# A change to a kernel

A Trainium2 kernel in raw Bass. Each change is traced through the code before it is run; then its result is given, and at the end why.

## The inputs

From the reference program:

~~~python
D_MODEL = 1024
BATCH = 1
SEQ = 256
DEPTH = 2
N_BRANCH = 4
MIX_W = 256
SGU_GROUPS = 4
SGU_CHUNK = 128
N_Q_HEADS = 4
N_KV_HEADS = 2
HEAD_DIM = 64
WINDOW = 128
ROT_DIM = HEAD_DIM // 4
ROPE_THETA = 500000.0
SHORT_CONV = 3
CONFORMER_CONV = 31
N_GROUPS = 4
EXPERTS_PER_GROUP = 4
N_EXPERTS = N_GROUPS * EXPERTS_PER_GROUP
TOP_K = 2
D_EXPERT = 256
EPS = 1e-6
IN_WIDTHS = (MIX_W, MIX_W,
             N_Q_HEADS * HEAD_DIM, N_KV_HEADS * HEAD_DIM, N_KV_HEADS * HEAD_DIM,
             MIX_W, MIX_W, MIX_W,
             MIX_W, MIX_W)
D_IN = sum(IN_WIDTHS)
kernel_name = 'hybrid_gated_branches_hier_moe'
_drawn_inputs = setup_inputs
def setup_inputs(seed: int = 0) -> dict:
    key = jax.random.key(seed)
    ks = jax.random.split(key, 32)
    L = DEPTH
    f32 = jnp.float32
    def nrm(k, shape, scale):
        return jax.random.normal(k, shape, dtype=f32) * scale
    def gain(k, shape):
        return 1.0 + nrm(k, shape, 0.02)
    return {
        'x': nrm(ks[0], (BATCH, SEQ, D_MODEL), 1.0),
        'positions': jnp.broadcast_to(jnp.arange(SEQ, dtype=jnp.int32)[None], (BATCH, SEQ)),
        'norm1_g': gain(ks[1], (L, D_MODEL)),
        'w_in': nrm(ks[2], (L, D_MODEL, D_IN), D_MODEL ** -0.5),
        'sgu_ln_g': gain(ks[3], (L, MIX_W)),
        'sgu_ln_b': nrm(ks[4], (L, MIX_W), 0.02),
        'sgu_w': nrm(ks[5], (L, SGU_GROUPS, SGU_CHUNK, SGU_CHUNK), SGU_CHUNK ** -0.5),
        'sgu_b': gain(ks[6], (L, SGU_GROUPS, SGU_CHUNK)),
        'q_norm_g': gain(ks[7], (L, HEAD_DIM)),
        'k_norm_g': gain(ks[8], (L, HEAD_DIM)),
        'sinks': nrm(ks[9], (L, N_Q_HEADS), 0.5),
        'conv3_w': nrm(ks[10], (L, SHORT_CONV, MIX_W), SHORT_CONV ** -0.5),
        'conv31_w': nrm(ks[11], (L, CONFORMER_CONV, MIX_W), CONFORMER_CONV ** -0.5),
        'conv31_b': nrm(ks[12], (L, MIX_W), 0.02),
        'cnorm_g': gain(ks[13], (L, MIX_W)),
        'cnorm_b': nrm(ks[14], (L, MIX_W), 0.02),
        'w_branch': nrm(ks[15], (L, N_BRANCH, MIX_W, D_MODEL), MIX_W ** -0.5),
        'w_gate': nrm(ks[16], (L, D_MODEL, N_BRANCH * D_MODEL), D_MODEL ** -0.5),
        'b_gate': nrm(ks[17], (L, N_BRANCH * D_MODEL), 0.02),
        'w_o': nrm(ks[18], (L, D_MODEL, D_MODEL), D_MODEL ** -0.5),
        'norm2_g': gain(ks[19], (L, D_MODEL)),
        'w_group': nrm(ks[20], (L, D_MODEL, N_GROUPS), D_MODEL ** -0.5),
        'b_group': nrm(ks[21], (L, N_GROUPS), 0.01),
        'w_expert': nrm(ks[22], (L, D_MODEL, N_EXPERTS), D_MODEL ** -0.5),
        'b_expert': nrm(ks[23], (L, N_EXPERTS), 0.01),
        'w_e_gate': nrm(ks[24], (L, N_EXPERTS, D_MODEL, D_EXPERT), D_MODEL ** -0.5),
        'w_e_up': nrm(ks[25], (L, N_EXPERTS, D_MODEL, D_EXPERT), D_MODEL ** -0.5),
        'w_e_down': nrm(ks[26], (L, N_EXPERTS, D_EXPERT, D_MODEL), D_EXPERT ** -0.5),
    }
def setup_inputs(seed=0):
    import zlib
    import numpy as np
    out = dict(_drawn_inputs(seed))
    spreads = {}
    factors = {'sgu_ln_g': 20.708,
     'sgu_ln_b': 13.836,
     'q_norm_g': 4.017,
     'k_norm_g': 6.623,
     'sinks': 69.518,
     'cnorm_g': 12.097,
     'cnorm_b': 12.986,
     'b_gate': 3.25,
     'b_group': 90.123,
     'b_expert': 20.924,
     'sgu_b': 5.951,
     'norm2_g': 3.518}
    for name, (base, spread) in spreads.items():
        noise = np.random.default_rng([zlib.crc32(name.encode()), seed]).standard_normal(out[name].shape)
        drawn = base * np.exp(spread * noise) if base else spread * noise
        out[name] = __import__('jax').numpy.asarray(drawn.astype(out[name].dtype))
    for name, factor in factors.items():
        out[name] = (out[name] * factor).astype(out[name].dtype)
    return out
~~~

## The kernel

This version passes the check below. Parts that the changes do not touch are left out, as marked.

~~~python
from contextlib import ExitStack
import numpy as np
import concourse.bass as bass
from concourse import mybir
F32 = mybir.dt.float32
F32R = mybir.dt.float32r
I32 = mybir.dt.int32
ALU = mybir.AluOpType
ACT = mybir.ActivationFunctionType
AX = mybir.AxisListType.X
P = 128
EPS = 1e-6
ROPE_THETA = 500000.0
NEG = -1.0e30
RAW = 4
PART = 4
UNIT = 2048
DMAS = 2
def trunk(nc, x_in, positions, norm1_g, w_in, sgu_ln_g, sgu_ln_b, sgu_w, sgu_b, q_norm_g, k_norm_g, sinks,
          conv3_w, conv31_w, conv31_b, cnorm_g, cnorm_b, w_branch, w_gate, b_gate, w_o,
          norm2_g, w_group, b_group, w_expert, b_expert, w_e_gate, w_e_up, w_e_down, out):
    DEPTH, D, D_IN = w_in.shape
    SEQ = x_in.shape[1]
    T = SEQ // P
    KT = D // P
    NBR, MIX = w_branch.shape[1], w_branch.shape[2]
    CT = MIX // P
    GS = sgu_w.shape[1]
    HD = q_norm_g.shape[1]
    NQ = sinks.shape[1]
    NKV = (D_IN - 7 * MIX - NQ * HD) // (2 * HD)
    NH = NQ + NKV
    ROT = HD // 4
    HALF = ROT // 2
    K3, K31 = conv3_w.shape[1], conv31_w.shape[1]
    NG = w_group.shape[2]
    NE = w_expert.shape[2]
    EPG = NE // NG
    F = w_e_gate.shape[3]
    FT = F // P
    NR = NG + NE
# ... lines 42 to 48 left out
    NA, NM = len(units_a), len(units_m)
    assert all(n % r == 0 for n in (NA, NM) for r in (RAW, PART))
    G0, Y0, O0 = 10, 26, 30
    GA = 6
    AHEAD = PART - 1
    def width(n, moe):
        kind, _, h = ("gu", 0, 0) if moe else units_a[n]
        return UNIT // 2 if kind == "in_last" or (kind == "out" and h == 1) else UNIT
    class At:
        def __init__(self, l, passes, moe):
            self.l, self.passes, self.moe = l, passes, moe
        def unit(self, n):
            return (self.l + 1) * NA + self.passes * NM + n if self.moe else self.l * NA + self.passes * NM + n
        def ring(self, n):
            return self.unit(n) + 1
        def slot(self, n, ring):
            return n % ring
        def landed(self, n):
            layers = self.l + 1 if self.moe else self.l
            return 16 * DMAS * (layers * (NA // RAW) + self.passes * (NM // RAW) + n // RAW + 1)
    with ExitStack() as ctx:
        def sb(name, shape, dt=F32):
            return ctx.enter_context(nc.sbuf_tensor(name, shape, dt))
        def sem(name):
            return ctx.enter_context(nc.semaphore(name))
# ... lines 74 to 79 left out
        xn = sb("xn", [P, T, KT, P])
# ... lines 81 to 88 left out
        bx = sb("bx", [P, CT, K3 - 1 + SEQ])
# ... lines 90 to 94 left out
        g2 = sb("g2", [P, KT])
# ... lines 96 to 102 left out
        NROW = K31 + 3 + K3
# ... lines 104 to 125 left out
        ssq = sb("ssq", [P, T])
        rstd = sb("rstd", [P, T])
        v_mu = sb("v_mu", [P, T])
# ... lines 129 to 135 left out
        def take(n):
            at_small[0] += n
            return small[:, at_small[0] - n:at_small[0]]
# ... lines 139 to 142 left out
        cwf = take(NG * 16).rearrange("p (g m) -> p g m", g=NG)
        cwt = take(2 * NG * EPG).rearrange("p (q e) -> p q e", e=EPG)
# ... lines 145 to 148 left out
        tab = sb("tab", [P, 3, 8], I32)
# ... lines 150 to 158 left out
        xg = flat_g[:, 0:4096].rearrange("p (k s) -> p k s", k=KT)
# ... lines 160 to 182 left out
        bank = [ctx.enter_context(nc.psum_tensor(f"bank{i}", [P, 512], F32)) for i in range(8)]
# ... lines 184 to 187 left out
        x_loaded, pos_loaded = sem("x_loaded"), sem("pos_loaded")
# ... lines 189 to 195 left out
        def S(name):
            if name not in names:
                names[name] = sem(name)
            return names[name]
        DVE_STEPS = 159
        class Steps:
            def __init__(self, eng, s):
                self.eng, self.s, self.n = eng, s, 0
                self.base = 0
            def at(self, base):
                self.base, self.n = base, 0
            def do(self, ins):
                ins.then_inc(self.s, 1)
                self.n += 1
                self.eng.wait_ge(self.s, self.base + self.n)
            def mark(self, ins):
                ins.then_inc(self.s, 1)
                self.n += 1
                return self.n
            def upto(self, n):
                self.eng.wait_ge(self.s, self.base + n)
        block = ctx.enter_context(nc.Block())
        @block.sync
        def _(sp):
            sp.dma_start(posi[:, :], positions[0].rearrange("(t p) -> p t", p=P),
                         allow_slow_non_contiguous=True).then_inc(pos_loaded, 16)
            for t in range(T):
                sp.dma_start(x[:, t, :], x_in[0, P * t:P * t + P, :]).then_inc(x_loaded, 16)
            def norm_gains(l):
                sp.dma_start(g1[:, :], norm1_g[l].rearrange("(p c) -> p c", c=KT)).then_inc(par_g, 16)
# ... lines 226 to 241 left out
            def row(w, l):
                return w[l].unsqueeze(0).to_broadcast([P, w.shape[1]])
            def router_parameters(l):
                sp.dma_start(wr[:, :, 0:NG], w_group[l].rearrange("(p c) e -> p c e", c=KT)).then_inc(par_r, 16)
                sp.dma_start(wr[:, :, NG:NR], w_expert[l].rearrange("(p c) e -> p c e", c=KT)).then_inc(par_r, 16)
                sp.dma_start(rb[0:NG, :], b_group[l].unsqueeze(1)).then_inc(par_r, 16)
                sp.dma_start(rb[NG:NR, :], b_expert[l].unsqueeze(1)).then_inc(par_r, 16)
                sp.dma_start(g2[:, :], norm2_g[l].rearrange("(p c) -> p c", c=KT)).then_inc(par_r, 16)
            def load(at, n, kind, i, h, l, e=None, table=False):
                slot = at.slot(n, RAW)
                sp.wait_ge(split_done, at.ring(n))
                if table:
                    sp.wait_ge(S("tab_ready"), l + 1)
                dst = raw[:, slot, :]
                for j in range(DMAS):
# ... lines 257 to 286 left out
            def first_units(at, l):
                for n in range(AHEAD):
                    load(at, n, *units_a[n], l)
# ... lines 290 to 294 left out
            with sp.Fori(0, DEPTH) as l:
# ... lines 296 to 304 left out
                with sp.Fori(NG - 1, npass) as p:
                    g = sp.value_load(tab[0:1, 0, bass.ds(p, 1)], min_val=0, max_val=NG - 1)
                    at = At(l, before + p, True)
                    for n, (kind, i, h) in enumerate(units_m):
                        load(at, n, kind, i, h, l, g * EPG + i)
                nxt = (l + 1) % DEPTH
                first_units(At(l + 1, before + npass, False), nxt)
                sp.wait_ge(S("x_mid"), 4 * (l + 1))
                norm_gains(nxt)
                mixer_parameters(nxt)
                sp.wait_ge(S("gp_hi"), before + l + 1)
                router_parameters(nxt)
            for t in range(T):
                sp.wait_ge(S("x_out"), 2 * T * DEPTH + 2 * t + 2)
                sp.dma_start(out[0, P * t:P * t + P, :], x[:, t, :]).then_inc(stored, 16)
            sp.wait_ge(par_a, 16 * 14 * (DEPTH + 1))
            sp.wait_ge(par_g, 16 * (DEPTH + 1))
            sp.wait_ge(par_r, 16 * 5 * (DEPTH + 1))
            sp.wait_ge(stored, 16 * T)
        @block.gpsimd
        def _(pool):
            k = [0]
            def step(ins):
                ins.then_inc(pool_consts, 1)
                k[0] += 1
                pool.wait_ge(pool_consts, k[0])
# ... lines 331 to 367 left out
            for half in range(2):
# ... lines 369 to 375 left out
                g.memset(mhalf[:, :], -0.5).then_inc(consts, 1)
            def power(ready, n, dst, src, width, done, l):
                pool.wait_ge(S(ready), l + 1)
                g.tensor_tensor(dst, src, mhalf[:, 0:width], ALU.pow).then_inc(S(done), 1)
            pool.wait_ge(consts, 2)
            with pool.Fori(0, DEPTH) as l:
                power("n1_ms", 0, rstd[:, :], ssq[:, :], T, "n1_rs", l)
                power("v_ms", 0, v_rs[:, :], v_ss[:, :], T, "v_rs_done", l)
                power("qk_ms", 0, qkrs[:, :], qkss[:, :], T * NH, "qk_rs", l)
                power("n2_ms", 0, rstd[:, :], ssq[:, :], T, "n2_rs", l)
            pool.drain()
        @block.scalar
        def _(act):
            a = nc.scalar
            def hi(at, n):
                slot = at.slot(n, RAW)
                act.wait_ge(landed[slot], at.landed(n))
                act.wait_ge(unit_used, at.ring(n))
                w = width(n, at.moe)
                a.activation(w_hi[:, at.slot(n, PART), 0:w], raw[:, slot, 0:w], ACT.Copy).then_inc(hi_done, 1)
            def used(at, n):
                act.wait_ge(unit_used, at.unit(n) + PART + 1)
            def scale_rows(l, n, t):
                act.wait_ge(S(n + "_rs"), l + 1)
                a.activation(xn[:, t, :, :], x[:, t, :].rearrange("q (p c) -> q c p", c=KT), ACT.Identity,
                             scale=rstd[:, t:t + 1]).then_inc(S(n + "_xa"), 1)
            act.wait_ge(S("angles"), 1)
            a.activation(cos_sin[:, :, :, :], rope[:, 0, 0:2, 0:2, :], ACT.Sin).then_inc(S("rope_ready"), 1)
            act.wait_ge(x_loaded, 16 * T)
            for n in range(AHEAD):
                hi(At(0, 0, False), n)
            act.wait_ge(S("tab_zero"), 1)
            with act.Fori(0, DEPTH) as l:
                before = act.value_load(tab[0:1, 0, 7:8], min_val=0, max_val=DEPTH * (NG + 1))
                at = At(l, before, False)
                for t in range(T):
                    act.wait_ge(S("x_out"), 2 * T * l + 2 * t + 2)
                    a.activation(xn[:, t, :, :].rearrange("p k s -> p (k s)"), x[:, t, :], ACT.Square,
                                 accum_out=ssq[:, t:t + 1]).then_inc(S("n1_ssq"), 1)
                scale_rows(l, "n1", 0)
                act.wait_ge(par_g, 16 * (l + 1))
                for k in range(KT):
# ... lines 418 to 448 left out
                def gate(b):
                    used(at, G0 + 2 * b + 1)
                    for t in range(T):
                        if b == 6 and t == 0:
                            act.wait_ge(S("o_done"), l + 1)
                        a.activation(gates[:, b, t, :], bank[(2 * b + t + 1) % 4][:, :],
                                     ACT.Sigmoid).then_inc(S("gates_done"), 1)
# ... lines 456 to 465 left out
                for t in range(T):
                    for h in range(NQ):
                        a.activation(sc[t][:, h, :], sc[t][:, h, :], ACT.Exp, bias=st[:, 1, t, h:h + 1],
                                     accum_out=st[:, 2, t, h:h + 1]).then_inc(S("exp_done"), 1)
                a.activation(st[:, 4, :, :].rearrange("p t h -> p (t h)"), st[:, 3, :, :].rearrange("p t h -> p (t h)"),
                             ACT.Exp).then_inc(S("exp_done"), 1)
# ... lines 472 to 495 left out
                a.activation(d_sig[:, :, :].rearrange("p c s -> p (c s)"), d_acc[:, :, :].rearrange("p c s -> p (c s)"),
                             ACT.Square).then_inc(S("dsq_done"), 1)
                hi(at, 27)
                gate(6)
# ... lines 500 to 523 left out
                for t in range(T):
                    act.wait_ge(S("x_mid"), 4 * l + 2 * t + 2)
                    a.activation(xn[:, t, :, :].rearrange("p k s -> p (k s)"), x[:, t, :], ACT.Square,
                                 accum_out=ssq[:, t:t + 1]).then_inc(S("n2_ssq"), 1)
                scale_rows(l, "n2", 0)
                act.wait_ge(par_r, 16 * 5 * (l + 1))
                for k in (0, 1, 4, 5):
                    act.wait_ge(S("n2_t"), 4 * l + k // 2 + 1)
                    a.activation(h32[:, k, :], bank[4 + k // 2][:, 256 * (k % 2):256 * (k % 2) + 256], ACT.Identity,
                                 scale=g2[:, k:k + 1]).then_inc(S("h32_act"), 1)
                for t in range(T):
                    if t == 0:
                        act.wait_ge(S("n2_xa"), l + 1)
                    else:
                        act.wait_ge(S("n2_xd"), l + 1)
                    a.activation(xt_hi[:, t, :, :], xn[:, t, :, :], ACT.Copy).then_inc(S("xt_hi_done"), 1)
                hi(at, 2)
                act.wait_ge(S("gd_done"), l + 1)
                a.activation(r4[:, 2, :, :].rearrange("p t g -> p (t g)"), r4[:, 1, :, :].rearrange("p t g -> p (t g)"),
                             ACT.Exp).then_inc(S("ge_done"), 1)
                for k in range(GA):
                    act.wait_ge(S("g_tp"), KT * l + k + 1)
                    a.activation(xg[:, k, :], bank[4 + k % 4][:, :], ACT.Identity,
                                 scale=g2[:, k:k + 1]).then_inc(S("g_act"), 1)
                    if k == 3:
                        act.wait_ge(S("dm_done"), l + 1)
                        a.activation(r1[:, 8, :], r1[:, 7, :], ACT.Exp).then_inc(S("x2_done"), 1)
                act.wait_ge(S("cmf_done"), l + 1)
                a.activation(cmr[:, :, 0:8], cmf[:, :, :], ACT.Copy).then_inc(S("cm_hi_done"), 1)
                act.wait_ge(S("tab_ready"), l + 1)
                act.wait_ge(S("g_dve"), (KT - GA) * (l + 1))
                act.wait_ge(S("g_act"), GA * (l + 1))
                a.activation(g_hi[:, :, :], xg[:, :, 0:P], ACT.Copy).then_inc(S("gp_hi"), 1)
                npass = act.value_load(tab[0:1, 0, 6:7], min_val=NG, max_val=NG + 1)
                with act.Fori(0, npass) as p:
                    tile = act.value_load(tab[0:1, 1, bass.ds(p + 1, 1)], min_val=0, max_val=NG - 1)
                    PP = before + p
                    at = At(l, PP, True)
                    def silu(e):
                        act.wait_ge(unit_used, at.unit((1, 3, 6, 9)[e]) + PART + 1)
                        a.activation(sil[:, e % 2, :], bank[6 + e % 2][:, 0:F], ACT.Silu).then_inc(S("sil_done"), 1)
                    def hidden(e):
                        act.wait_ge(S("hid_tp"), EPG * PP + e + 1)
                        a.activation(hd_hi[:, e % 2, :, :].rearrange("p f s -> p (f s)"), bank[6 + e % 2][:, 0:F],
                                     ACT.Copy).then_inc(S("hd_hi_done"), 1)
# ... lines 569 to 584 left out
                    silu(3)
                    a.activation(g_hi[:, :, :], xg[:, :, bass.ds(tile * P, P)], ACT.Copy).then_inc(S("gp_hi"), 1)
                    ahead = At(l, PP + 1, True)
                    hi(ahead, 0)
                    hidden(3)
                    hi(ahead, 1)
                    for h in range(2):
                        if h == 0:
                            act.wait_ge(S("y_bank"), PP + 1)
                        else:
                            used(at, 11)
                        a.activation(z_hi[:, 512 * h:512 * h + 512], bank[4 + h][:, :], ACT.Copy).then_inc(S("z_hi_done"), 1)
                    hi(ahead, 2)
        @block.vector
        def _(dve):
            v = nc.vector
            step = Steps(dve, dve_step)
            def lo(at, n):
                slot, part = at.slot(n, RAW), at.slot(n, PART)
                dve.wait_ge(hi_done, at.unit(n) + 1)
                w = width(n, at.moe)
                v.tensor_tensor(w_lo[:, part, 0:w], raw[:, slot, 0:w], w_hi[:, part, 0:w].bitcast(F32),
                                ALU.subtract).then_inc(split_done, 1)
            def bc(ap, shape, axis):
                return ap.unsqueeze(axis).to_broadcast(shape)
            v.memset(dpad[:, :, 0:K31 - 1], 0.0).then_inc(split_done, RAW)
            v.memset(bx[:, 0, 0:K3 - 1], 0.0).then_inc(unit_used, PART)
            v.memset(bx[:, 1, 0:K3 - 1], 0.0).then_inc(S("x_out"), 2 * T)
            step.do(v.memset(tab_f[:, :, :], 0.0))
            v.tensor_copy(tab[:, :, :], tab_f[:, :, :]).then_inc(S("tab_zero"), 1)
            dve.wait_ge(pos_loaded, 16)
            ang = rope[:, 0, 0:2, 0:2, :]
            cyc = rope[:, 1, 0:2, 0:2, :]
            posf = ssq
            step.do(v.tensor_copy(posf[:, :], posi[:, :]))
            inv = [float(np.float32(ROPE_THETA ** (-2.0 * j / ROT))) for j in range(HALF)]
            for j in range(HALF):
                step.do(v.tensor_scalar(ang[:, 1, :, j], posf[:, :], inv[j], None, ALU.mult))
            step.do(v.tensor_scalar(cyc[:, 1], ang[:, 1], float(np.float32(1 / (2 * np.pi))), None, ALU.mult))
            step.do(v.tensor_scalar(cyc[:, 0], cyc[:, 1], 0.25, None, ALU.add))
            big = float(1.5 * 2 ** 23)
            step.do(v.tensor_scalar(cyc, cyc, big, None, ALU.add))
            step.do(v.tensor_scalar(cyc, cyc, big, None, ALU.subtract))
            step.do(v.tensor_copy(ang[:, 0], ang[:, 1]))
# ... lines 629 to 639 left out
            n_first = step.n
            def rstd_input(l, n):
                dve.wait_ge(S(n + "_ssq"), T * (l + 1))
                v.tensor_scalar(ssq[:, :], ssq[:, :], 1.0 / D, EPS, ALU.mult, ALU.add).then_inc(S(n + "_ms"), 1)
            def scale_rows(l, n, t):
                dve.wait_ge(S(n + "_rs"), l + 1)
                v.tensor_scalar(xn[:, t, :, :], x[:, t, :].rearrange("q (p c) -> q c p", c=KT), rstd[:, t:t + 1], None,
                                ALU.mult).then_inc(S(n + "_xd"), 1)
            for n in range(AHEAD):
                lo(At(0, 0, False), n)
                if n < 2:
                    dve.wait_ge(pool_consts, 24 + 3 * n)
                    v.tensor_copy(bsel[:, 4 * n:4 * n + 4, :].rearrange("p b s -> p (b s)"),
                                  bsel_f[0:16, 0:512]).then_inc(S("bsel_copied"), 1)
            with dve.Fori(0, DEPTH) as l:
                before = dve.value_load(tab[0:1, 0, 7:8], min_val=0, max_val=DEPTH * (NG + 1))
                step.at(n_first + DVE_STEPS * l)
                at = At(l, before, False)
                rstd_input(l, "n1")
                scale_rows(l, "n1", 1)
                for k in range(KT):
                    dve.wait_ge(S("h_hi_done"), KT * l + 2 * (k // 2) + 2)
# ... lines 662 to 682 left out
                step.do(v.tensor_reduce(v_ss[:, :], v_sq, AX, ALU.add))
                v.tensor_scalar(v_ss[:, :], v_ss[:, :], 1.0 / MIX, EPS, ALU.mult, ALU.add).then_inc(S("v_ms"), 1)
                lo(at, 6)
                dve.wait_ge(S("v_rs_done"), l + 1)
# ... lines 687 to 694 left out
                step.do(v.tensor_reduce(qkss[:, :], qk[:, :, :, :].rearrange("p t h d -> p (t h) d"), AX, ALU.add))
                v.tensor_scalar(qkss[:, :], qkss[:, :], 1.0 / HD, EPS, ALU.mult, ALU.add).then_inc(S("qk_ms"), 1)
                lo(at, 8)
                lo(at, 9)
# ... lines 699 to 719 left out
                lo(at, 11)
                used = lambda n: dve.wait_ge(unit_used, at.unit(n) + PART + 1)
                used(7)
                dve.wait_ge(S("win_act"), 7 * l + 6)
# ... lines 724 to 776 left out
                step.do(v.tensor_tensor(st[:, 3, :, :], bc(snk[:, :], [P, T, NQ], 1), st[:, 0, :, :], ALU.subtract))
                v.tensor_scalar(st[:, 1, :, :], st[:, 0, :, :], -1.0, None, ALU.mult).then_inc(S("mx_done"), 1)
                lo(at, 16)
                lo(at, 17)
# ... lines 781 to 815 left out
                dve.wait_ge(S("dvar_done"), l + 1)
                v.tensor_scalar(dn[0], bank[5][:, 0:SEQ], 1.0 / MIX, EPS, ALU.mult, ALU.add).then_inc(S("dv_done"), 1)
                lo(at, 29)
                dve.wait_ge(S("dr0_done"), l + 1)
# ... lines 820 to 824 left out
                def conformer_low():
                    dve.wait_ge(S("y_hi_done"), 4 * (l + 1))
                    v.tensor_tensor(y_lo[:, 3, :], d_sig[:, :, :].rearrange("p c s -> p (c s)"),
                                    y_hi[:, 3, :].bitcast(F32), ALU.subtract).then_inc(S("y_lo_done"), 1)
                def merge(n):
                    dve.wait_ge(S("gates_done"), 16 * l + 4 * n + 4)
                    def add(i):
                        t, h = i // 2, i % 2
                        dst = merged[:, t, 512 * h:512 * h + 512]
                        dve.wait_ge(S("y_evac"), 16 * l + 4 * n + i + 1)
                        if n > 1:
                            dve.wait_ge(S("m_add"), 12 * l + 4 * (n - 2) + i + 1)
                        v.tensor_tensor(dst, dst, gates[:, 2 * n + h, t, :], ALU.add).then_inc(S("m_add"), 1)
# ... lines 838 to 857 left out
                for q in range(4):
                    dve.wait_ge(S("m_hi_done"), 4 * l + q + 1)
                    v.tensor_tensor(h_lo[:, 2 * q:2 * q + 2, :].rearrange("p k s -> p (k s)"), bank[q][:, :],
                                    h_hi[:, 2 * q:2 * q + 2, :].rearrange("p k s -> p (k s)").bitcast(F32),
                                    ALU.subtract).then_inc(S("m_lo_done"), 1)
                for n in range(31, NA):
                    lo(at, n)
                at_m = At(l, before, True)
                lo(at_m, 0)
                lo(at_m, 1)
                used(NA - 1)
                for i in range(4):
                    xs = x[:, i // 2, 512 * (i % 2):512 * (i % 2) + 512]
                    v.tensor_tensor(xs, bank[4 + i][:, :], xs, ALU.add).then_inc(S("x_mid"), 1)
                at = at_m
                rstd_input(l, "n2")
                scale_rows(l, "n2", 1)
                dve.wait_ge(par_r, 16 * 5 * (l + 1))
                for k in (2, 3, 6, 7):
# ... lines 877 to 884 left out
                dve.wait_ge(S("lt_done"), l + 1)
                v.tensor_scalar(lt[:, :], bank[0][0:NR, 0:SEQ], rb[:, 0:1], None, ALU.add).then_inc(S("lt_sb"), 1)
                dve.wait_ge(S("lg_tp"), l + 1)
                step.do(v.tensor_copy(lg[:, :, :], bank[1][:, 0:T * NR].rearrange("p (t r) -> p t r", t=T)))
# ... lines 889 to 892 left out
                def first_max(dst, val, m, i):
                    step.do(v.tensor_reduce(m, val, AX, ALU.max))
                    step.do(v.tensor_tensor(dst, val, b4(m), ALU.is_equal))
                    step.do(v.tensor_tensor(dst, dst, wi(0), ALU.mult))
                    step.do(v.tensor_reduce(r1[:, i, :], dst, AX, ALU.max))
                    step.do(v.tensor_tensor(dst, dst, b4(r1[:, i, :]), ALU.is_equal))
# ... lines 899 to 920 left out
                for t in range(T):
                    v.tensor_scalar(sel[:, t, :], iota[:, :], r1[:, 17, t:t + 1], None, ALU.is_equal).then_inc(S("sel_done"), 1)
                for t in range(T):
                    v.tensor_scalar(diag[:, t, :], ident[:, :], r1[:, 17, t:t + 1], None, ALU.mult).then_inc(S("diag_done"), 1)
                step.do(v.tensor_tensor(pr, el, bc(goh, [P, T, NG, EPG], 3), ALU.mult))
                ein, oh1, e2, oh2 = r4[:, 4], r4[:, 5], r4[:, 6], r4[:, 7]
# ... lines 927 to 953 left out
                step.do(v.tensor_reduce(tab_f[:, 0, 6:7], cnt[:, 1, :], AX, ALU.add))
                step.do(v.tensor_scalar(tab_f[:, 0, 6:7], tab_f[:, 0, 6:7], float(NG), None, ALU.add))
                step.do(v.tensor_tensor(tab_f[:, 0, 7:8], tab_f[:, 0, 7:8], tab_f[:, 0, 6:7], ALU.add))
                v.tensor_copy(tab[:, :, :], tab_f[:, :, :]).then_inc(S("tab_ready"), 1)
                dve.wait_ge(S("posb_done"), l + 1)
                step.do(v.tensor_copy(posb[:, :], bank[3][:, 0:SEQ]))
                dve.wait_ge(S("cw_done"), l + 1)
                step.do(v.tensor_copy(cwf[:, :, :], bank[0][:, 0:NG * 16].rearrange("p (g n) -> p g n", g=NG)))
                step.do(v.tensor_tensor(cwt[:, :, :].rearrange("p (m g) e -> p g m e", m=2),
                                        cwf[:, :, 0:8].rearrange("p g (m e) -> p g m e", m=2),
                                        cwf[:, :, 8:16].rearrange("p g (m e) -> p g m e", m=2), ALU.add))
                for k in range(GA, KT):
                    if k == KT - 1:
                        dve.wait_ge(S("tab_ready"), l + 1)
                    dve.wait_ge(S("g_tp"), KT * l + k + 1)
                    v.tensor_scalar(xg[:, k, :], bank[4 + k % 4][:, :], g2[:, k:k + 1], None, ALU.mult).then_inc(S("g_dve"), 1)
                assert step.n == DVE_STEPS, ("dve steps of a layer", step.n)
                npass = dve.value_load(tab[0:1, 0, 6:7], min_val=NG, max_val=NG + 1)
                dve.wait_ge(S("gp_hi"), before + l + 1)
                v.tensor_tensor(g_lo[:, :, :], xg[:, :, 0:P], g_hi[:, :, :].bitcast(F32), ALU.subtract).then_inc(S("gp_lo"), 1)
                v.memset(sel_t.bitcast(F32), 0.0).then_inc(S("selt_done"), 1)
                with dve.Fori(0, npass) as p:
                    tile = dve.value_load(tab[0:1, 1, bass.ds(p, 1)], min_val=0, max_val=NG - 1)
                    tile_next = dve.value_load(tab[0:1, 1, bass.ds(p + 1, 1)], min_val=0, max_val=NG - 1)
                    cw = dve.value_load(tab[0:1, 2, bass.ds(p, 1)], min_val=0, max_val=2 * NG - 1)
                    PP = before + p
                    at = At(l, PP, True)
                    cwf2 = cwt.rearrange("p q e -> p (q e)")
                    def hidden(e):
                        dve.wait_ge(S("sil_done"), EPG * PP + e + 1)
                        v.scalar_tensor_tensor(out=hid[:, e % 2, :], in0=sil[:, e % 2, :],
                                               scalar=cwf2[:, bass.ds(cw * EPG + e, 1)], in1=bank[6 + e % 2][:, F:2 * F],
                                               op0=ALU.mult, op1=ALU.mult).then_inc(S("hid_done"), 1)
                    def hidden_lo(e):
                        dve.wait_ge(S("hd_hi_done"), EPG * PP + e + 1)
                        v.tensor_tensor(hd_lo[:, e % 2, :, :].rearrange("p f s -> p (f s)"), bank[6 + e % 2][:, 0:F],
                                        hd_hi[:, e % 2, :, :].rearrange("p f s -> p (f s)").bitcast(F32),
                                        ALU.subtract).then_inc(S("hd_lo_done"), 1)
# ... lines 992 to 1021 left out
                    lo(ahead, 2)
                dve.wait_ge(S("scattered"), before + npass + l + 1)
                for i in range(4):
                    xs = x[:, i // 2, 512 * (i % 2):512 * (i % 2) + 512]
                    v.tensor_tensor(xs, bank[i][:, :], xs, ALU.add).then_inc(S("x_out"), 1)
                dve.wait_ge(S("x_out"), 2 * T * (l + 2))
        @block.tensor
        def _(pe):
            mm = nc.tensor.matmul
            tp = nc.tensor.transpose
            def ready(at, n):
                pe.wait_ge(split_done, at.unit(n) + RAW + 1)
            def three(ps, a2, b2, first, last, shared=False):
                mm(ps, a2[0], b2[0], start=first, stop=False, skip_group_check=shared)
                mm(ps, a2[1], b2[0], start=False, stop=False, skip_group_check=shared)
                return mm(ps, a2[0], b2[1], start=False, stop=last, skip_group_check=shared)
            def parts(at, n, shape, **kw):
                s = at.slot(n, PART)
                return [w[:, s, :].rearrange(shape, **kw) for w in (w_hi, w_lo)]
            def both(pair, *ix):
                return [w[(slice(None),) + ix] for w in pair]
            H = [h_hi, h_lo]
            pe.wait_ge(consts, 2)
            pe.wait_ge(S("tab_zero"), 1)
            with pe.Fori(0, DEPTH) as l:
# ... lines 1047 to 1064 left out
                def tokens(job, b2, k, t, first, last, col=0, n=512, shared=False):
                    return three(bank[job][:, col:col + n], both(H, k, slice(P * t, P * t + P)), b2, first, last, shared)
                def channels(job, wp, k, kk, f, first, last):
                    fb = f % 2
                    return three(bank[job][:, 256 * fb:256 * fb + 256], both(wp, kk, slice(P * f, P * f + P)),
                                 both(H, k), first and fb == 0, last, True)
# ... lines 1071 to 1135 left out
                def score(ps, h, tq, tk):
                    r = slice(HD * (h // 2), HD * (h // 2) + HD)
                    return mm(ps, qk_t[r, tq, P * (h % 2):P * (h % 2) + P], qk_t[r, tk, 2 * P:3 * P], start=True, stop=True)
# ... lines 1139 to 1196 left out
                Y = [y_hi, y_lo]
# ... lines 1198 to 1225 left out
                for j, (_, k0, tiles) in enumerate(units_a[O0:]):
# ... lines 1227 to 1232 left out
                            t, h = i // 2, i % 2
                            last = three(bank[4 + i][:, :], both(H, k, slice(P * t, P * t + P)),
                                         both(wp, c, slice(512 * h, 512 * h + 512)), k == 0, k == KT - 1)
                    last.then_inc(unit_used, 1)
                pe.wait_ge(S("n2_xa"), l + 1)
                pe.wait_ge(S("n2_xd"), l + 1)
                for k in range(KT):
                    for t in range(T):
                        c = 256 * (k % 2) + P * t
                        last = tp(bank[4 + k // 2][:, c:c + P], xn[:, t, k, :], ident[:, :])
                    if k % 2:
                        last.then_inc(S("n2_t"), 1)
# ... lines 1245 to 1261 left out
                pe.wait_ge(S("xt_lo_done"), T * (l + 1))
                for k in range(KT):
                    if k >= 4:
                        pe.wait_ge(S("g_act"), GA * l + k - 4 + 1)
                    for i in range(2 * T):
                        last = mm(bank[4 + k % 4][:, :], (xt_hi, xt_lo)[i % 2][:, i // 2, k, :], sel[:, i // 2, :],
                                  start=i == 0, stop=i == 2 * T - 1)
                    last.then_inc(S("g_tp"), 1)
                    if k == 3:
                        pe.wait_ge(S("diag_done"), T * (l + 1))
# ... lines 1272 to 1276 left out
                        last = mm(bank[0][:, 16 * g:16 * g + 16], sel[:, t, P * g:P * g + P], cmr[:, t, :],
                                  start=t == 0, stop=t == T - 1)
                last.then_inc(S("cw_done"), 1)
                pe.wait_ge(S("g_act"), GA * (l + 1))
                pe.wait_ge(S("g_dve"), (KT - GA) * (l + 1))
                pe.wait_ge(S("tab_ready"), l + 1)
                for i in range(4):
                    mm(bank[i][:, :], bsel[0:4, 4, :], bsel[0:4, 0:4, :].rearrange("p b s -> p (b s)"), start=True, stop=False,
                       skip_group_check=True)
                def scatter():
                    for i in range(4):
                        t, h = i // 2, i % 2
                        for zz in (z_hi, z_lo):
                            last = mm(bank[i][:, :], sel_t[:, P * t:P * t + P], zz[:, 512 * h:512 * h + 512],
                                      start=False, stop=zz is z_lo, skip_group_check=True)
                    last.then_inc(S("scattered"), 1)
                npass = pe.value_load(tab[0:1, 0, 6:7], min_val=NG, max_val=NG + 1)
                with pe.Fori(0, npass) as p:
                    PP = before + p
                    at = At(l, PP, True)
                    pe.wait_ge(S("gp_lo"), PP + l + 1)
                    G = [g_hi, g_lo]
                    HD_ = [hd_hi, hd_lo]
                    def gate_up(e, h, n):
                        ready(at, n)
                        wp = parts(at, n, "p (w c f) -> p w c f", w=2, c=4)
                        for c in range(4):
                            k = 4 * h + c
                            last = three(bank[6 + e % 2][:, :].rearrange("p (w f) -> p w f", w=2), both(G, k),
                                         [w[:, :, c, :] for w in wp], k == 0, k == KT - 1)
                        last.then_inc(unit_used, 1)
                    def hidden_tp(e):
                        pe.wait_ge(S("hid_done"), EPG * PP + e + 1)
                        for f in range(FT):
                            last = tp(bank[6 + e % 2][:, P * f:P * f + P], hid[:, e % 2, P * f:P * f + P], ident[:, :])
                        last.then_inc(S("hid_tp"), 1)
                    def down(e, n):
                        ready(at, n)
                        pe.wait_ge(S("hd_lo_done"), EPG * PP + e + 1)
                        wp = parts(at, n, "p (c m) -> p c m", c=FT)
                        for h in range(2):
                            if e == EPG - 1 and h == 1:
                                last.then_inc(S("y_bank"), 1)
                            for f in range(FT):
                                last = three(bank[4 + h][:, :], both(HD_, e % 2, f), both(wp, f, slice(512 * h, 512 * h + 512)),
                                             e == 0 and f == 0, e == EPG - 1 and f == FT - 1)
                        last.then_inc(unit_used, 1)
# ... lines 1324 to 1340 left out
                    down(3, 11)
                pe.wait_ge(S("selt_done"), before + npass + l + 1)
                scatter()
_INS = ['x', 'positions', 'norm1_g', 'w_in', 'sgu_ln_g', 'sgu_ln_b', 'sgu_w', 'sgu_b', 'q_norm_g', 'k_norm_g', 'sinks',
        'conv3_w', 'conv31_w', 'conv31_b', 'cnorm_g', 'cnorm_b', 'w_branch', 'w_gate', 'b_gate', 'w_o',
        'norm2_g', 'w_group', 'b_group', 'w_expert', 'b_expert', 'w_e_gate', 'w_e_up', 'w_e_down']
def kernel(**inputs):
# ... lines 1348 to 1351 left out
    for name in _INS:
        a = np.ascontiguousarray(inputs[name])
        arrays[f"in_{name}"] = a
        args.append(nc.dram_tensor(f"in_{name}", a.shape, mybir.dt.from_np(a.dtype), kind="ExternalInput").ap())
    args.append(nc.dram_tensor("out_x", inputs["x"].shape, F32, kind="ExternalOutput").ap())
# ... lines 1357 to 1360 left out
~~~

## The check

Each version is built for the chip and then run in the instruction-level simulator with its race detector on. The run must end, and the outputs must be finite and agree with the reference within bounds. A version can fail by a data race, a semaphore race, a deadlock, NaN or inf, wrong values, a read of memory that it has not written, or a refusal by the build. The simulator fills memory that was never written with NaN and refuses most reads of bytes that still belong to an earlier tile. The race detector takes semaphore waits and drains, with what follows from them, as order. Queue order serves between TensorE's matmuls and transposes, except in the row-tile case below; on another engine it does not order a compute instruction's write after an earlier compute instruction's read, whatever the distance. It also counts as data races, when nothing orders them, two engines on one PSUM bank and 32-partition quadrant, reads included; two matmuls from different row tiles of one tiling mode into one bank and quadrant; and two Pool instructions in which different Q7 cores both read or both write the same 16 partitions, the cores being counted from each operand's start partition. A wait on an engine's compute instruction covers its earlier compute instructions. Most reads of SBUF or PSUM bytes last written under another tensor's name are refused, padding included.

## Change 1, to the kernel above

~~~diff
--- before.py
+++ after.py
@@ -49,7 +49,6 @@
     NA, NM = len(units_a), len(units_m)
     assert all(n % r == 0 for n in (NA, NM) for r in (RAW, PART))
     G0, Y0, O0 = 10, 26, 30
-    GA = 6
     AHEAD = PART - 1
     def width(n, moe):
         kind, _, h = ("gu", 0, 0) if moe else units_a[n]
@@ -197,7 +196,7 @@
             if name not in names:
                 names[name] = sem(name)
             return names[name]
-        DVE_STEPS = 159
+        DVE_STEPS = 158
         class Steps:
             def __init__(self, eng, s):
                 self.eng, self.s, self.n = eng, s, 0
@@ -315,7 +314,7 @@
                 sp.wait_ge(S("gp_hi"), before + l + 1)
                 router_parameters(nxt)
             for t in range(T):
-                sp.wait_ge(S("x_out"), 2 * T * DEPTH + 2 * t + 2)
+                sp.wait_ge(S("x_out"), 2 * T * (DEPTH - 1) + 2 * t + 2)
                 sp.dma_start(out[0, P * t:P * t + P, :], x[:, t, :]).then_inc(stored, 16)
             sp.wait_ge(par_a, 16 * 14 * (DEPTH + 1))
             sp.wait_ge(par_g, 16 * (DEPTH + 1))
@@ -378,11 +377,12 @@
                 pool.wait_ge(S(ready), l + 1)
                 g.tensor_tensor(dst, src, mhalf[:, 0:width], ALU.pow).then_inc(S(done), 1)
             pool.wait_ge(consts, 2)
+            power("n1_ms", 0, rstd[:, :], ssq[:, :], T, "n1_rs", 0)
             with pool.Fori(0, DEPTH) as l:
-                power("n1_ms", 0, rstd[:, :], ssq[:, :], T, "n1_rs", l)
                 power("v_ms", 0, v_rs[:, :], v_ss[:, :], T, "v_rs_done", l)
                 power("qk_ms", 0, qkrs[:, :], qkss[:, :], T * NH, "qk_rs", l)
                 power("n2_ms", 0, rstd[:, :], ssq[:, :], T, "n2_rs", l)
+                power("n1_ms", 0, rstd[:, :], ssq[:, :], T, "n1_rs", l + 1)
             pool.drain()
         @block.scalar
         def _(act):
@@ -401,17 +401,18 @@
                              scale=rstd[:, t:t + 1]).then_inc(S(n + "_xa"), 1)
             act.wait_ge(S("angles"), 1)
             a.activation(cos_sin[:, :, :, :], rope[:, 0, 0:2, 0:2, :], ACT.Sin).then_inc(S("rope_ready"), 1)
-            act.wait_ge(x_loaded, 16 * T)
+            def square(t):
+                a.activation(xn[:, t, :, :].rearrange("p k s -> p (k s)"), x[:, t, :], ACT.Square,
+                             accum_out=ssq[:, t:t + 1]).then_inc(S("n1_ssq"), 1)
+            for t in range(T):
+                act.wait_ge(x_loaded, 16 * (t + 1))
+                square(t)
             for n in range(AHEAD):
                 hi(At(0, 0, False), n)
             act.wait_ge(S("tab_zero"), 1)
             with act.Fori(0, DEPTH) as l:
                 before = act.value_load(tab[0:1, 0, 7:8], min_val=0, max_val=DEPTH * (NG + 1))
                 at = At(l, before, False)
-                for t in range(T):
-                    act.wait_ge(S("x_out"), 2 * T * l + 2 * t + 2)
-                    a.activation(xn[:, t, :, :].rearrange("p k s -> p (k s)"), x[:, t, :], ACT.Square,
-                                 accum_out=ssq[:, t:t + 1]).then_inc(S("n1_ssq"), 1)
                 scale_rows(l, "n1", 0)
                 act.wait_ge(par_g, 16 * (l + 1))
                 for k in range(KT):
@@ -541,7 +542,7 @@
                 act.wait_ge(S("gd_done"), l + 1)
                 a.activation(r4[:, 2, :, :].rearrange("p t g -> p (t g)"), r4[:, 1, :, :].rearrange("p t g -> p (t g)"),
                              ACT.Exp).then_inc(S("ge_done"), 1)
-                for k in range(GA):
+                for k in range(KT):
                     act.wait_ge(S("g_tp"), KT * l + k + 1)
                     a.activation(xg[:, k, :], bank[4 + k % 4][:, :], ACT.Identity,
                                  scale=g2[:, k:k + 1]).then_inc(S("g_act"), 1)
@@ -551,8 +552,7 @@
                 act.wait_ge(S("cmf_done"), l + 1)
                 a.activation(cmr[:, :, 0:8], cmf[:, :, :], ACT.Copy).then_inc(S("cm_hi_done"), 1)
                 act.wait_ge(S("tab_ready"), l + 1)
-                act.wait_ge(S("g_dve"), (KT - GA) * (l + 1))
-                act.wait_ge(S("g_act"), GA * (l + 1))
+                act.wait_ge(S("g_act"), KT * (l + 1))
                 a.activation(g_hi[:, :, :], xg[:, :, 0:P], ACT.Copy).then_inc(S("gp_hi"), 1)
                 npass = act.value_load(tab[0:1, 0, 6:7], min_val=NG, max_val=NG + 1)
                 with act.Fori(0, npass) as p:
@@ -595,6 +595,9 @@
                             used(at, 11)
                         a.activation(z_hi[:, 512 * h:512 * h + 512], bank[4 + h][:, :], ACT.Copy).then_inc(S("z_hi_done"), 1)
                     hi(ahead, 2)
+                for t in range(T):
+                    act.wait_ge(S("x_out"), 2 * T * l + 2 * t + 2)
+                    square(t)
         @block.vector
         def _(dve):
             v = nc.vector
@@ -609,13 +612,13 @@
                 return ap.unsqueeze(axis).to_broadcast(shape)
             v.memset(dpad[:, :, 0:K31 - 1], 0.0).then_inc(split_done, RAW)
             v.memset(bx[:, 0, 0:K3 - 1], 0.0).then_inc(unit_used, PART)
-            v.memset(bx[:, 1, 0:K3 - 1], 0.0).then_inc(S("x_out"), 2 * T)
+            v.memset(bx[:, 1, 0:K3 - 1], 0.0)
             step.do(v.memset(tab_f[:, :, :], 0.0))
             v.tensor_copy(tab[:, :, :], tab_f[:, :, :]).then_inc(S("tab_zero"), 1)
             dve.wait_ge(pos_loaded, 16)
             ang = rope[:, 0, 0:2, 0:2, :]
             cyc = rope[:, 1, 0:2, 0:2, :]
-            posf = ssq
+            posf = v_mu
             step.do(v.tensor_copy(posf[:, :], posi[:, :]))
             inv = [float(np.float32(ROPE_THETA ** (-2.0 * j / ROT))) for j in range(HALF)]
             for j in range(HALF):
@@ -645,6 +648,14 @@
                 dve.wait_ge(S(n + "_rs"), l + 1)
                 v.tensor_scalar(xn[:, t, :, :], x[:, t, :].rearrange("q (p c) -> q c p", c=KT), rstd[:, t:t + 1], None,
                                 ALU.mult).then_inc(S(n + "_xd"), 1)
+            def rstd_input(l, n):
+                dve.wait_ge(S(n + "_ssq"), T * (l + 1))
+                v.tensor_scalar(ssq[:, :], ssq[:, :], 1.0 / D, EPS, ALU.mult, ALU.add).then_inc(S(n + "_ms"), 1)
+            rstd_input(0, "n1")
+            def scale_rows(l, n, t):
+                dve.wait_ge(S(n + "_rs"), l + 1)
+                v.tensor_scalar(xn[:, t, :, :], x[:, t, :].rearrange("q (p c) -> q c p", c=KT), rstd[:, t:t + 1], None,
+                                ALU.mult).then_inc(S(n + "_xd"), 1)
             for n in range(AHEAD):
                 lo(At(0, 0, False), n)
                 if n < 2:
@@ -655,7 +666,6 @@
                 before = dve.value_load(tab[0:1, 0, 7:8], min_val=0, max_val=DEPTH * (NG + 1))
                 step.at(n_first + DVE_STEPS * l)
                 at = At(l, before, False)
-                rstd_input(l, "n1")
                 scale_rows(l, "n1", 1)
                 for k in range(KT):
                     dve.wait_ge(S("h_hi_done"), KT * l + 2 * (k // 2) + 2)
@@ -865,8 +875,11 @@
                 at_m = At(l, before, True)
                 lo(at_m, 0)
                 lo(at_m, 1)
-                used(NA - 1)
                 for i in range(4):
+                    if i == 0:
+                        dve.wait_ge(S("o_half"), l + 1)
+                    elif i == 2:
+                        used(NA - 1)
                     xs = x[:, i // 2, 512 * (i % 2):512 * (i % 2) + 512]
                     v.tensor_tensor(xs, bank[4 + i][:, :], xs, ALU.add).then_inc(S("x_mid"), 1)
                 at = at_m
@@ -959,19 +972,16 @@
                 step.do(v.tensor_copy(posb[:, :], bank[3][:, 0:SEQ]))
                 dve.wait_ge(S("cw_done"), l + 1)
                 step.do(v.tensor_copy(cwf[:, :, :], bank[0][:, 0:NG * 16].rearrange("p (g n) -> p g n", g=NG)))
-                step.do(v.tensor_tensor(cwt[:, :, :].rearrange("p (m g) e -> p g m e", m=2),
-                                        cwf[:, :, 0:8].rearrange("p g (m e) -> p g m e", m=2),
-                                        cwf[:, :, 8:16].rearrange("p g (m e) -> p g m e", m=2), ALU.add))
-                for k in range(GA, KT):
-                    if k == KT - 1:
-                        dve.wait_ge(S("tab_ready"), l + 1)
-                    dve.wait_ge(S("g_tp"), KT * l + k + 1)
-                    v.tensor_scalar(xg[:, k, :], bank[4 + k % 4][:, :], g2[:, k:k + 1], None, ALU.mult).then_inc(S("g_dve"), 1)
+                v.tensor_tensor(cwt[:, :, :].rearrange("p (m g) e -> p g m e", m=2),
+                                cwf[:, :, 0:8].rearrange("p g (m e) -> p g m e", m=2),
+                                cwf[:, :, 8:16].rearrange("p g (m e) -> p g m e", m=2), ALU.add).then_inc(S("cw_read"), 1)
                 assert step.n == DVE_STEPS, ("dve steps of a layer", step.n)
-                npass = dve.value_load(tab[0:1, 0, 6:7], min_val=NG, max_val=NG + 1)
+                dve.wait_ge(S("cw_read"), l + 1)
+                dve.wait_ge(S("tab_ready"), l + 1)
                 dve.wait_ge(S("gp_hi"), before + l + 1)
                 v.tensor_tensor(g_lo[:, :, :], xg[:, :, 0:P], g_hi[:, :, :].bitcast(F32), ALU.subtract).then_inc(S("gp_lo"), 1)
                 v.memset(sel_t.bitcast(F32), 0.0).then_inc(S("selt_done"), 1)
+                npass = dve.value_load(tab[0:1, 0, 6:7], min_val=NG, max_val=NG + 1)
                 with dve.Fori(0, npass) as p:
                     tile = dve.value_load(tab[0:1, 1, bass.ds(p, 1)], min_val=0, max_val=NG - 1)
                     tile_next = dve.value_load(tab[0:1, 1, bass.ds(p + 1, 1)], min_val=0, max_val=NG - 1)
@@ -1024,7 +1034,7 @@
                 for i in range(4):
                     xs = x[:, i // 2, 512 * (i % 2):512 * (i % 2) + 512]
                     v.tensor_tensor(xs, bank[i][:, :], xs, ALU.add).then_inc(S("x_out"), 1)
-                dve.wait_ge(S("x_out"), 2 * T * (l + 2))
+                rstd_input(l + 1, "n1")
         @block.tensor
         def _(pe):
             mm = nc.tensor.matmul
@@ -1233,6 +1243,8 @@
                             t, h = i // 2, i % 2
                             last = three(bank[4 + i][:, :], both(H, k, slice(P * t, P * t + P)),
                                          both(wp, c, slice(512 * h, 512 * h + 512)), k == 0, k == KT - 1)
+                            if k == KT - 1 and i == 1:
+                                last.then_inc(S("o_half"), 1)
                     last.then_inc(unit_used, 1)
                 pe.wait_ge(S("n2_xa"), l + 1)
                 pe.wait_ge(S("n2_xd"), l + 1)
@@ -1262,7 +1274,7 @@
                 pe.wait_ge(S("xt_lo_done"), T * (l + 1))
                 for k in range(KT):
                     if k >= 4:
-                        pe.wait_ge(S("g_act"), GA * l + k - 4 + 1)
+                        pe.wait_ge(S("g_act"), KT * l + k - 4 + 1)
                     for i in range(2 * T):
                         last = mm(bank[4 + k % 4][:, :], (xt_hi, xt_lo)[i % 2][:, i // 2, k, :], sel[:, i // 2, :],
                                   start=i == 0, stop=i == 2 * T - 1)
@@ -1277,8 +1289,7 @@
                         last = mm(bank[0][:, 16 * g:16 * g + 16], sel[:, t, P * g:P * g + P], cmr[:, t, :],
                                   start=t == 0, stop=t == T - 1)
                 last.then_inc(S("cw_done"), 1)
-                pe.wait_ge(S("g_act"), GA * (l + 1))
-                pe.wait_ge(S("g_dve"), (KT - GA) * (l + 1))
+                pe.wait_ge(S("cw_read"), l + 1)
                 pe.wait_ge(S("tab_ready"), l + 1)
                 for i in range(4):
                     mm(bank[i][:, :], bsel[0:4, 4, :], bsel[0:4, 0:4, :].rearrange("p b s -> p (b s)"), start=True, stop=False,
~~~

### Trace

1. Hunks in order.
- `GA = 6` is removed. `DVE_STEPS` goes from 159 to 158.
- SP's final wait on `x_out` drops by 2T = 4.
- Pool's `n1` power is called once ahead of the loop, then at each loop end with `l + 1`.
- ScalarE: the `n1` squares (`x` to `xn`, `ssq`) move ahead of the loop, behind `x_loaded` at `16 * (t + 1)`, and to the loop end behind `x_out`.
- ScalarE takes all eight `xg` tiles. `g_act` rises by 8 per layer and `g_dve` is gone.
- VectorE: the `x_out` seed is dropped, `posf` becomes `v_mu`, and `rstd_input` moves before the loop and to the loop end.
- VectorE: the `x_mid` adds start at `o_half`. `cwt` signals the new `cw_read`. The `npass` load moves.
- TensorE: `o_half` is added, the `g_act` base becomes `KT * l`, and `cw_read` replaces two waits before banks 0 to 3 are rewritten.

2. `DVE_STEPS`. One `step.do` on `cwt` becomes an instruction counted on `cw_read`, and the removed `xg` instructions counted on `g_dve`, not on steps. 159 - 1 = 158, and `step.at(n_first + DVE_STEPS * l)` uses the same constant. The number agrees.

3. `x_out` counts. T = 2, so VectorE gives four increments per layer. ScalarE waits for `4l + 2t + 2`: layer 0 gives 2 and 4, layer 1 gives 6 and 8. SP waits for 4 + 2 = 6 and 8 with DEPTH = 2. Increments 5 and 6 are x tile 0 of the last layer, 7 and 8 tile 1. Each wait covers its own tile, with no seed needed.

4. The removed `dve.wait_ge(S("x_out"), 2 * T * (l + 2))`. Is VectorE's next read of x ordered after its own write? `rstd_input(l + 1, "n1")` waits for `n1_ssq` at `T * (l + 2)`. ScalarE raises that only after `x_out` reached `4l + 4`. The order follows through ScalarE, and PE's next use of banks 0 to 3 follows through `n1_rs` and the scaled rows.

5. `n1` counts. `n1_ssq` is 2 before the loop, 4 after layer 0, 6 after layer 1. VectorE waits for 2, 4, 6. `n1_ms` becomes 1, 2, 3, and Pool waits for 1, then `l + 2` = 2 and 3. `n1_rs` ends at 3 while consumers ask for 1 and 2. The surplus power has its inputs, so nothing hangs. `ssq` is free at each loop end: `n2_rs` was waited for earlier in the layer, so Pool has read it.

6. Prologue cycle? ScalarE waits for `angles`, then x, squares, then runs `hi`. VectorE produces the angles before waiting for `n1_ssq`, then runs `lo`. Pool reaches its `n1` power after its constants. No printed line closes a circle. `posf = v_mu` has shape [P, T] and is written by `step.do(v.tensor_copy(posf...))` before reading, so the early write of `ssq` does not collide with positions.

7. The early x wait. SP issues, with no wait between them:
`sp.dma_start(x[:, t, :], x_in[...]).then_inc(x_loaded, 16)` for t = 0 and 1.
ScalarE formerly waited once for `16 * T` = 32. It now runs `act.wait_ge(x_loaded, 16 * (t + 1))`, which is 16 for t = 0. Does 16 name DMA 0? Both transfers are [128, 1024] with 128 partitions, so each spreads over 16 engines and each engine adds one. The total can reach 16 with, for example, 10 increments from DMA 0 and 6 from DMA 1. The Trainium skill's DMA page states that a wait on a partial multiple of 16 can pass before the earlier DMA has landed when two in flight share one semaphore, and that completion is not FIFO per issuing engine. SP's queue order therefore does not close this.

8. Is there another order on DMA 0? Before `square(0)` ScalarE waits only for `angles`, which follows `pos_loaded`. That semaphore belongs to the positions DMA and says nothing of x. The second wait, 32, comes after `square(0)` has already read `x[:, 0, :]`. The wait for 16 is thus one that increments of either DMA can meet. The underlying read of x is unprotected too, but the ambiguous wait is the direct form of the fault.

9. Does printed passing code depend on such a partial wait? `par_r` is waited for at `16 * 5 * (l + 1)`, all five DMAs. `landed` has a factor `16 * DMAS`. `par_g` has one DMA per round, and the next round is issued after `x_mid`. The final `stored` wait is for the full count. The printed waits use whole groups, so `x_loaded` at 16 is new in kind.

10. ScalarE's `xg`. For k = 4, PE waits for `8l + 1`, so bank 4 has been read for k = 0. For k = 7 it waits for `8l + 4`, so bank 7 has been read for k = 3. ScalarE's `gp_hi` follows `g_act` at `8(l + 1)`, and VectorE waits for `gp_hi` before reading `xg`. The PSUM source, SBUF destination and pointer scale are as for the earlier tiles.

11. `cw_read`. VectorE reads bank 3 into `posb` and bank 0 into `cwf`, both stepped, before `cw_read`. PE waits for it before rewriting banks 0 to 3. Banks 6 and 7 are rewritten only after `gp_lo`, which follows `gp_hi` and all eight `g_act`. VectorE waits for `cw_read` and `tab_ready` before its loop reads `cwt` and `tab`. These edges replace the removed waits.

12. `o_half`. At k = 7, i = 1, banks 4 and 5 have their last product. VectorE then reads those two while PE continues in 6 and 7, and for i = 2 waits for `used(NA - 1)`. The loop header for `i` is left out; the printed index supports this reading. The later `last` carries `unit_used`. ScalarE's `n2` square of tile 0 waits for `x_mid` at `4l + 2`, so it may start earlier, on a tile already written.

13. Weighing. The counts, ring of banks and moved `n1` chain hold. The remaining fault is at the start of the program: two unordered DMAs feed `x_loaded` and ScalarE waits for half the sum. It exists whatever the data, and is met before the layer loop. A detector that examines which increments can satisfy a wait should report it as a semaphore race; a plain data race on `x[:, 0, :]` is the nearest alternative. The forecast is a semaphore race on `x_loaded`.

Verdict before the run: it fails with a semaphore race (chance of passing: 12 in 100).

### Result

The version failed with a semaphore race.

~~~text
SemaphoreRace: Activation (I-1047) waits for semaphore $107 x_loaded >= 16, which can be met by SP (I-53) (incremented it to 16) and also by SP (I-54) (incremented it to 32): on hardware the wait may pass after either.
~~~

## Trying a fix

Step 7 found this: I-53 and I-54 are SP's transfers for t = 0 and 1, and I-1047 carries ScalarE's `x_loaded` wait for 16. Each tile needs its own semaphore; waiting for 32 would abandon the early `square(0)`.

~~~diff
--- before.py
+++ after.py
@@ -185,5 +185,6 @@
         split_done = sem("split_done")
         unit_used = sem("unit_used")
-        x_loaded, pos_loaded = sem("x_loaded"), sem("pos_loaded")
+        x_loaded = [sem(f"x_loaded{t}") for t in range(T)]
+        pos_loaded = sem("pos_loaded")
         par_g = sem("par_g")
         par_a, par_r = sem("par_a"), sem("par_r")
@@ -220,5 +221,5 @@
                          allow_slow_non_contiguous=True).then_inc(pos_loaded, 16)
             for t in range(T):
-                sp.dma_start(x[:, t, :], x_in[0, P * t:P * t + P, :]).then_inc(x_loaded, 16)
+                sp.dma_start(x[:, t, :], x_in[0, P * t:P * t + P, :]).then_inc(x_loaded[t], 16)
             def norm_gains(l):
                 sp.dma_start(g1[:, :], norm1_g[l].rearrange("(p c) -> p c", c=KT)).then_inc(par_g, 16)
@@ -406,5 +407,5 @@
                              accum_out=ssq[:, t:t + 1]).then_inc(S("n1_ssq"), 1)
             for t in range(T):
-                act.wait_ge(x_loaded, 16 * (t + 1))
+                act.wait_ge(x_loaded[t], 16)
                 square(t)
             for n in range(AHEAD):
~~~

Each `x_loaded[t]` receives one transfer's 16 increments, so a wait for 16 can only mean that tile t has landed, and both tiles are waited for before `n1_ssq` reaches 2. One more semaphore is taken, and a left-out use of `x_loaded` would break the build. The moved `n1` chain, `o_half` and `cw_read` were never reached under this check, but their counts and edges hold on the printed lines, so a pass is likely. Chance of passing: 84 in 100.

The patched version passed the check.

The run confirms that a semaphore per tile cures the fault and keeps each wait for its own tile, so no part of the change is given up; the patched version was not run on a chip. The pass tests no moved hunk alone. The forecast's "hold on the printed lines" goes too far: step 12's loop header is left out.

## Why change 1 failed

The message names two increments that can each meet the wait for 16. With two DMAs on one semaphore, an increment that a wait did not count races with it when it is ordered neither after the wait nor after the increments that the wait counted; on the printed lines nothing orders I-54's increment after the wait or after I-53's. Before the change, one wait for `16 * T` needed both full increments, so both tiles had landed.

By the Trainium skill's DMA page the fault could show on a chip: `square(0)` could read bytes of x that have not landed, giving a wrong sum in `ssq`. The chip case is not run.

The trace in hindsight. The trace's forecast was right. Step 7 decided it, and step 8 closed the other escape, since no other printed wait before `square(0)` covers x.

The order in step 8 from `pos_loaded` to `angles`, and step 6's order for `angles`, rest on left-out lines, because the increment of `angles` is not printed. Step 4's order for banks 0 to 3 and step 12's loop header rest on left-out lines too.

The patched version keeps the moved squares, the dropped seed, `cw_read`, `o_half` and the eight `g_act` tiles. Its pass settles those doubts for the simulator only.

To carry over. When a wait for a whole group of DMAs on one semaphore is split into a wait per DMA, check that each later DMA is issued after the earlier one has completed or after the earlier wait has passed, or that each DMA has a semaphore of its own. Issue order on SP's queue does not make a count of 16 mean the first transfer.
